# A change to a kernel

A Trainium2 kernel in raw Bass. Each change is traced through the code before it is run; then its result is given, and at the end why.

## The inputs

From the reference program:

~~~python
D_MODEL = 1024
BATCH = 1
SEQ = 256
DEPTH = 2
N_META = 16
BLOCK = 128
N_A_LAYERS = DEPTH // 2
N_B_LAYERS = DEPTH - N_A_LAYERS
CONV_WIDTH = 31
N_HEADS = 8
HEAD_DIM = D_MODEL // (2 * N_HEADS)
V_DIM = 2 * HEAD_DIM
ROT_DIM = HEAD_DIM // 4
ROPE_THETA = 500000.0
PEER_HEADS = 8
PEER_KEYS = 128
PEER_EXPERTS = PEER_KEYS * PEER_KEYS
PEER_HALF = 128
PEER_QDIM = 2 * PEER_HALF
PEER_TOPK = 16
PEER_CHUNK = 128
EPS = 1e-6
N_MIXERS = 3
HEAD_DIM_2 = 64
N_HEADS_2 = D_MODEL // HEAD_DIM_2
D_FF = 4 * D_MODEL
ROPE_THETA_2 = 10000.0
NORM_EPS = 1e-6
NEG_INF = -1e30
NSA_KV_GROUPS = 4
NSA_CMP_LEN = 32
NSA_CMP_STRIDE = 16
NSA_CMP_HIDDEN = 4 * HEAD_DIM_2
NSA_SEL_LEN = 64
NSA_TOP_N = 16
NSA_WINDOW = 512
NSA_SEL_QBLOCK = 32
NSA_FORCE_BONUS = 1000.0
FOX_QBLOCK = 128
SWA_KV_HEADS = 2
SWA_WINDOW = 128
BAND_QBLOCK = 128
N_LAYERS_A = len(range(0, DEPTH, N_MIXERS))
N_LAYERS_B = len(range(1, DEPTH, N_MIXERS))
N_LAYERS_C = len(range(2, DEPTH, N_MIXERS))
def setup_inputs(seed=0):
    out = dict(first_inputs(seed))
    for name, value in second_inputs(seed + 1).items():
        if name != "x":
            out[name + "_2"] = value
    return out
def setup_inputs(seed=0):
    import zlib
    import numpy as np
    out = dict(_drawn_inputs(seed))
    spreads = {}
    factors = {'a_norm_g': 8.0,
     'a_pw1_b': 3.706,
     'a_ln_g': 5.103,
     'a_ln_b': 3.687,
     'kv_norm_g': 6.938,
     'b_norm_g': 8.0,
     'b_lambda_k2': 3.258,
     'b_subln_g': 7.771,
     'f_norm_g': 8.0,
     'f_wq': 3.143,
     'f_subkey1': 3.248,
     'f_subkey2': 3.227,
     'f_u': 3.524,
     'f_v': 3.118,
     'final_norm_g': 5.728}
    for name, (base, spread) in spreads.items():
        noise = np.random.default_rng([zlib.crc32(name.encode()), seed]).standard_normal(out[name].shape)
        drawn = base * np.exp(spread * noise) if base else spread * noise
        out[name] = jnp.asarray(drawn.astype(out[name].dtype))
    for name, factor in factors.items():
        out[name] = (out[name] * factor).astype(out[name].dtype)
    return out
~~~

## The kernel

This version passes the check below. Parts that the changes do not touch are left out, as marked.

~~~python
from contextlib import ExitStack
import numpy as np
import concourse.bass as bass
from concourse import mybir
F32 = mybir.dt.float32
F32R = mybir.dt.float32r
U32 = mybir.dt.uint32
I32 = mybir.dt.int32
ALU = mybir.AluOpType
ACT = mybir.ActivationFunctionType
AX_X = mybir.AxisListType.X
P = 128
D = 1024
NC = D // P
META = 16
SEQ = 256
T0 = META + SEQ
NT = SEQ // P
CONV_W = 31
EPS = 1e-6
HEADS = 8
TOPK = 16
KEYS = 128
LAM_INIT = float(0.8 - 0.6 * np.exp(-0.3 * 1))
NEG = -1e30
# ... lines 26 to 31 left out
NCMP = (SEQ - CMP_L) // CMP_STEP + 1
GROUPS = 4
SCALE = 0.125
# ... lines 35 to 38 left out
NCAND = sum(na * nb for _, na, nb in CAND_ROWS)
# ... lines 40 to 56 left out
STAGES = [
# ... lines 58 to 65 left out
    ("dense", dict(chunks=2 * KEYS - EARLY[0], what="peer", tokens=SEQ, n=KEYS, early=EARLY[0], layer=0, meta=True,
                   finals=NC, joined=True)),
# ... lines 68 to 77 stand in the diff
    ("peer_select", dict(layer=1, tokens=SEQ)),
    ("dense", dict(chunks=2 * KEYS - EARLY[1], what="peer", tokens=SEQ, n=KEYS, early=EARLY[1], layer=1, finals=NC,
                   joined=True)),
# ... lines 81 to 94 left out
    ("norm", dict(gain="norm_g_2", gi=6, tokens=SEQ, squares=NC, of="halves", joined=True)),
    ("dense", dict(chunks=2 * FFC, what="mlp", tokens=SEQ, n=FFC, early=0, layer=0, gi=7, squares=NC, joined=True)),
    ("norm_add", dict(finals=NC // 2, joined=True)),
# ... lines 98 to 109 stand in the diff
        bars += not q.get("joined")
        squares_n += q.get("squares", 0)
# ... lines 112 to 118 left out
        rope_chunks += {"kv_proj": 8, "q_proj": 8, "nsa_proj": 14}.get(kind, 0)
        if kind == "dense":
# ... lines 121 to 129 stand in the diff
            picks += NT
        out.append(s)
# ... lines 132 to 135 left out
def build_program(nc, dram, spill, meta_dram, out):
    stages = lay_out_stages()
    with ExitStack() as ctx:
        def sb(name, shape, dt=F32):
            return ctx.enter_context(nc.sbuf_tensor(name, shape, dt))
        def sem(name):
            return ctx.enter_context(nc.semaphore(name))
        h = sb("h", [P, NC, T0])
        x_hi = sb("x_hi", [P, NC, T0], F32R)
        x_lo = sb("x_lo", [P, NC, T0], F32R)
# ... lines 146 to 159 left out
        small = sb("small", [P, 96])
# ... lines 161 to 166 left out
        arena = sb("arena", [P, ARENA])
        banks = ctx.enter_context(nc.psum_tensor("banks", [P, 8, 512], F32))
        cols = {}
        at = 0
# ... lines 171 to 173 left out
        ident, mean_w, iota = cols["ident"], cols["mean_w"], cols["iota"]
# ... lines 175 to 208 left out
        pv.at = max(pv.at, pq.at)
# ... lines 210 to 213 left out
        first = dict(tk, hit=hit0, code=pv(HEADS, NCAND), posf=pv(HEADS, TOPK), ex=pv(HEADS, TOPK))
# ... lines 215 to 217 left out
        pv.at = P * KEYS
        second = dict(tk, hit=pv(HEADS * TOPK, NCAND), code=pv(HEADS, NCAND), posf=pv(HEADS, TOPK), ex=pv(HEADS, TOPK))
# ... lines 220 to 235 left out
        av = Carve()
# ... lines 237 to 245 stand in the diff
        mo = o_sq.rearrange("p t n -> p (t n)").rearrange("p (c t) -> p c t", c=NC)
# ... lines 247 to 255 stand in the diff
            set_b[name] = arena[:, at:at + n]
# ... lines 257 to 261 left out
        at = cc_at
# ... lines 263 to 272 left out
        cc.at = (cc.at + 7) // 8 * 8
# ... lines 274 to 282 left out
        cc.at = max(cc.at, fz_end)
        rope_out = Carve(cc.at)(3, SEQ)
        pair_p = cc(3, 2 * SEQ)
        cc.at = (cc.at + 7) // 8 * 8
# ... lines 287 to 290 left out
        cc.at = max(cc.at, blocks_at + 2 * 2 * 2 * SEQ)
# ... lines 292 to 299 left out
        v_at = 4 * NC * SEQ
        fox_v_hi, fox_v_lo = rounded("fox_v_hi", v_at, 2, 8, 2, P), rounded("fox_v_lo", cmp_at, 2, 8, 2, P)
# ... lines 302 to 308 stand in the diff
        cmp_pT_hi = rounded("cmp_pT_hi", cmp_at + 128 + 2 * NC * P, 2, SEQ)
        cmp_pT_lo = rounded("cmp_pT_lo", cmp_at + 128 + 2 * NC * P + 2 * SEQ, 2, SEQ)
        decay = nc.alloc_sbuf_tensor_at("decay", [16, 2, 2 * SEQ], F32R, offset=arena_from + 4 * decay_at)
        pair_row_max, pair_neg_max, pair_row_sum, pair_coef_ = (att_small[:, i] for i in range(4))
# ... lines 313 to 325 stand in the diff
        x_scaled, x_hi_ready, x_lo_ready = sem("x_scaled"), sem("x_hi_ready"), sem("x_lo_ready")
# ... lines 327 to 360 left out
        raw_ready, rot_ready, cos_ready, rope_done = (sem(n) for n in ("raw_ready", "rot_ready", "cos_ready", "rope_done"))
# ... lines 362 to 367 left out
        act_ready, gated_ready = sem("act_ready"), sem("gated_ready")
# ... lines 369 to 375 stand in the diff
        pair_scored, pair_max, pair_exp, pair_coef = (sem(n) for n in ("pair_scored", "pair_max", "pair_exp", "pair_coef"))
        pair_scaled, pair_scaled_pool, pair_turned = (sem(n) for n in ("pair_scaled", "pair_scaled_pool", "pair_turned"))
        pair_hi, pair_lo, pair_weighed, out_hi, out_lo = (sem(n) for n in (
# ... lines 379 to 422 left out
            def mark(self, ins):
                ins.then_inc(self.sem, 1)
                self.n += 1
                return self.n
            def join(self, n=None):
                self.eng.wait_ge(self.sem, self.n if n is None else n)
            def link(self, ins):
                self.mark(ins)
                self.join()
# ... lines 432 to 497 left out
        def block_rows(eng, kv):
            src = (kcT, vcT)[kv]
            dst = blocks[kv].rearrange("p l (g c) -> p l g c", g=GROUPS)
            for g in range(GROUPS):
                rows = slice(64 * (g % 2), 64 * (g % 2) + 64)
                tokens = src[rows, g // 2].rearrange("p (c l f) -> p l f c", l=8, f=2)
                for par in range(2):
                    for half in range(2):
                        ins = eng.tensor_tensor(
                            dst[64 * par:64 * par + 64, 8 * half:8 * half + 8, g],
# ... lines 508 to 539 stand in the diff
                sp.dma_start(h[:, 2 * j:2 * j + 2, :], dram["x"][:, 2 * j:2 * j + 2]).then_inc(x_landed[j], 16)
# ... lines 541 to 597 left out
                def store(k, i=None):
                    sp.wait_ge(early_act_ready, plus(e0 + k + 1, i, 4))
                    sp.dma_start(spill[bass.ds(plus(k, i, 4), 1), :, 0:s["tokens"]].rearrange("a p n -> (a p) n"),
                                 early_act[:, k % 4, 0:s["tokens"]]).then_inc(spill_stored[k % 4], 16)
# ... lines 602 to 633 left out
        def _(pe):
# ... lines 635 to 638 left out
            def project(n, bank, tokens, i=None, x_run=None, parts=None):
                tk_ = tok_slice(tokens)
                for half in range(2):
                    pe.wait_ge(lo_ready, plus(2 * n + half + 1, i, 16))
                    for c in range(4):
                        cc_ = 4 * half + c
                        if x_run is not None:
                            pe.wait_ge(x_lo_ready, NC * x_run + cc_ + 1)
                        if parts is not None:
                            pe.wait_ge(parts[0], parts[1] + cc_ + 1)
                        mm = three(banks[:, bank, 0:tokens], lambda w: w[:, half_of(n, half), c * P:(c + 1) * P],
                                   x_hi[:, cc_, tk_], x_lo[:, cc_, tk_], cc_ == 0, cc_ == NC - 1)
                    mm.then_inc(half_used, 1)
# ... lines 652 to 680 left out
            def norm_twice(s):
# ... lines 682 to 688 left out
                spread_rstd(s["su0"] + 2, SEQ, rstd2_col, SEQ).then_inc(rstd_spread, 2)
# ... lines 690 to 699 left out
            def proj(s, tokens):
# ... lines 701 to 707 stand in the diff
# ... lines 708 to 714 left out
                tiles = peer_token_tiles(s["tokens"])
# ... lines 716 to 743 left out
                def turn(i):
                    pe.wait_ge(tile_picks, s["pt0"] + (len(tiles) if i else 1))
                    if i:
                        pe.wait_ge(picks_stored, s["pk0"] + i)
                    elif len(tiles) > NT:
                        pe.wait_ge(meta_x_ready, 1)
                    for j, src in enumerate((pk["k1"], pk["k2"], pk["gate"].rearrange("p a b -> p (a b)"))):
                        mm = pe.transpose(banks[:, 4, j * P:(j + 1) * P], src, ident)
                    mm.then_inc(picks_turned, 1)
# ... lines 753 to 892 left out
            def attend_pairs(s, units):
# ... lines 894 to 925 left out
                def turn(u):
                    pe.wait_ge(pair_scaled, p0 + u + 1)
                    pe.wait_ge(pair_scaled_pool, p0 + u + 1)
                    if u >= 2:
                        pe.wait_ge(pair_lo, p0 + u - 1)
                    for n, at in enumerate((SEQ + P, 0, SEQ)):
                        mm = pe.transpose(banks[:, 2 + u % 2, n * P:(n + 1) * P], pair_p[:, u % 3, at:at + P], ident)
                    mm.then_inc(pair_turned, 1)
                def weigh(u):
                    un = units[u]
                    pe.wait_ge(pair_lo, p0 + u + 1)
                    if un["first"] and un["chunk"] >= 2:
                        pe.wait_ge(out_lo, o0 + un["chunk"] - 1)
                    o = banks[:, 4 + un["chunk"] % 2, 0:SEQ]
                    first = un["first"]
                    if not fox and un["last"]:
                        if u == 3:
                            pe.wait_ge(cmp_pT_ready, 1)
                        pair, r = un["chunk"] // 4, un["chunk"] % 4
                        for v, p in ((vc_hi, cmp_pT_hi), (vc_hi, cmp_pT_lo), (vc_lo, cmp_pT_hi)):
                            pe.matmul(o, v[:, pair, r], p[:, pair], start=False, stop=False, skip_group_check=True)
                    for kt, (vh, vl) in enumerate(un["v"]):
                        at = SEQ if kt == 0 else 0
                        ph, pl = (pair_pT[:, u % 2, i, at:at + SEQ] for i in range(2))
                        for n, (v, p) in enumerate(((vh, ph), (vh, pl), (vl, ph))):
                            mm = pe.matmul(o, v, p, start=first, stop=un["last"] and kt == 1 and n == 2, skip_group_check=True)
                            first = False
                    mm.then_inc(pair_weighed, 1)
# ... lines 954 to 957 left out
                for u in range(len(units) + 3):
# ... lines 959 to 962 left out
                    if 2 <= u < len(units) + 2:
# ... lines 964 to 1012 stand in the diff
                        pe.wait_ge(bank_free, s["bf0"] + m - 3)
                    project(s["n0"] + m, m % 4, SEQ, x_run=s["x0"] - 1 if m == 0 else None)
# ... lines 1015 to 1020 left out
            for s in stages:
# ... lines 1022 to 1033 left out
                    proj_keep(s)
# ... lines 1035 to 1047 stand in the diff
            steps = Steps(act, act_step)
            def square(dst, src, n=1):
                act.activation(dst, src, ACT.Square).then_inc(squares_ready, n)
            def load_root_table():
                act.activation(small[:, 2:3], eps, ACT.Sqrt)
# ... lines 1053 to 1058 left out
            def norm_twice_roots(s):
                act.wait_ge(sum_ready, s["su0"] + 2)
# ... lines 1061 to 1152 left out
                tiles, e0 = peer_token_tiles(s["tokens"]), s["e0"]
# ... lines 1154 to 1161 left out
                    act.wait_ge(tile_scores, s["pt0"] + i + 1)
# ... lines 1163 to 1174 left out
                def store(g):
                    act.wait_ge(spread_summed, s["gg0"] + g + 1)
                    act.activation(arena[:, 256 * g:256 * (g + 1)], banks[:, g % 4, 0:256], ACT.Copy).then_inc(spread_stored, 1)
                def exps(i):
                    act.wait_ge(tops_ready, s["pt0"] + i + 1)
                    ex = tile_tk[i]["ex"]
                    act.activation(ex, ex, ACT.Exp).then_inc(exps_ready, 1)
# ... lines 1182 to 1338 left out
            def attend_pairs(s, units):
# ... lines 1340 to 1347 left out
                def exps(u):
                    act.wait_ge(pair_max, p0 + u + 1)
                    if u >= 3:
                        act.wait_ge(pair_turned, p0 + u - 2)
                    for t, n in enumerate((P, SEQ)):
                        ins = act.activation(pair_p[:, u % 3, t * SEQ:t * SEQ + n], banks[:, u % 2, t * SEQ:t * SEQ + n], ACT.Exp,
                                             bias=pair_neg_max[:, u % 3, t:t + 1], scale=SCALE,
                                             accum_out=pair_row_sum[:, u % 3, t:t + 1])
                    ins.then_inc(pair_exp, 1)
                def round_turned(u):
# ... lines 1358 to 1360 left out
                    act.activation(pair_pT[:, u % 2, 0, P:2 * SEQ], banks[:, 2 + u % 2, 0:3 * P], ACT.Copy).then_inc(pair_hi, 1)
                def round_out(u):
                    c = units[u]["chunk"]
                    act.wait_ge(pair_weighed, p0 + u + 1)
                    act.activation(x_hi[:, c, META:T0], banks[:, 4 + c % 2, 0:SEQ], ACT.Copy).then_inc(out_hi, 1)
                for u in range(len(units) + 4):
# ... lines 1367 to 1372 left out
                    if 2 <= u < len(units) + 2:
# ... lines 1374 to 1414 stand in the diff
                    act.wait_ge(half_used, 2 * (s["n0"] + m + 1))
                    dst = q_hi[:, m] if m < 8 else k_hi[:, m - 8]
                    act.activation(dst, banks[:, m % 4, 0:SEQ], ACT.Copy).then_inc(qk_hi, 1)
# ... lines 1418 to 1420 left out
                act.activation(fz[0:16, 2], fz[0:16, 1], ACT.Ln, bias=1.0).then_inc(forget_abs, 1)
                for m in range(16, 24):
                    follow(split_hi, act, s["n0"] + m)
                    if m == 18:
                        act.wait_ge(decay_split, 1)
                        act.activation(decay[:, 0].rearrange("p (a t) -> p a t", a=2),
                                       fz[0:16, 4].unsqueeze(1).broadcast_to([16, 2, SEQ]), ACT.Copy).then_inc(decay_hi, 1)
# ... lines 1428 to 1437 left out
            for s in stages:
# ... lines 1439 to 1449 left out
                elif kind == "q_proj":
# ... lines 1451 to 1463 stand in the diff
            steps = Steps(dve, dve_step)
# ... lines 1465 to 1527 left out
            def proj_add(s):
                tk_ = tok_slice(s["tokens"])
                for m in range(8):
# ... lines 1531 to 1533 left out
                    if s["bias"]:
                        ins = dve.scalar_tensor_tensor(out=dst, in0=src, scalar=vec("a_pw2_b", 0, m), in1=dst,
# ... lines 1536 to 1556 left out
                tiles = peer_token_tiles(s["tokens"])
                def tops(i):
                    t0, n = tiles[i]
                    k, nh, tk = s["pt0"] + i, tile_heads(t0), tile_tk[i]
# ... lines 1561 to 1563 left out
                    top16(P, lambda m: tile_scores_sb[i][:, m], tk["vals"], tk["idx"], tk["rest"], 2 * nh)\
# ... lines 1565 to 1579 left out
                        dve.wait_ge(tile_scores, s["pt0"] + len(tiles))
# ... lines 1581 to 1586 left out
                    k, nh, tk = s["pt0"] + i, tile_heads(t0), tile_tk[i]
# ... lines 1588 to 1737 left out
            def kv_proj(s):
# ... lines 1739 to 1741 left out
                dve.wait_ge(x_lo_ready, NC * b["x0"])
# ... lines 1743 to 1749 left out
            def q_proj(s):
                for j in range(2):
                    steps.link(dve.tensor_tensor(lam_tmp[:, j], lam_vecs[:, 2 * j], lam_vecs[:, 2 * j + 1], ALU.mult))
                dve.reduce_sum(lam_sum, lam_tmp, AX_X).then_inc(lam_sums, 1)
                rope(s, 8, SEQ, lambda m: qT[:, m], set_b["rope_sin"][:, META:T0])
# ... lines 1755 to 1760 stand in the diff
# ... lines 1761 to 1775 left out
            def nsa_compress(s):
# ... lines 1777 to 1800 left out
            def attend_pairs(s, units):
# ... lines 1802 to 1828 left out
                def maxima(u):
                    dve.wait_ge(pair_scored, p0 + u + 1)
                    steps.link(dve.reduce_max(pair_row_max[:, u % 3], banks[:, u % 2, :].rearrange("p (t k) -> p t k", t=2), AX_X))
                    dve.tensor_scalar(pair_neg_max[:, u % 3], pair_row_max[:, u % 3], -SCALE, None, ALU.mult).then_inc(pair_max, 1)
# ... lines 1833 to 1855 left out
                for u in range(len(units) + 4):
# ... lines 1857 to 1864 left out
                    if 2 <= u < len(units) + 2:
# ... lines 1866 to 1917 stand in the diff
                    hi, lo = (q_hi[:, m], q_lo[:, m]) if m < 8 else (k_hi[:, m - 8], k_lo[:, m - 8])
                    dve.wait_ge(qk_hi, m + 1)
                    dve.tensor_tensor(lo, banks[:, m % 4, 0:SEQ], hi.bitcast(F32), ALU.subtract).then_inc(bank_free, 1)
# ... lines 1921 to 1926 left out
                dve.tensor_scalar(fz[0:16, 4], fz[0:16, 2], -1.0 / SCALE, None, ALU.mult).then_inc(decay_split, 1)
# ... lines 1928 to 1950 left out
            for s in stages:
# ... lines 1952 to 1956 left out
# ... lines 1957 to 1963 stand in the diff
                    for m in range(s["chunks"]):
# ... lines 1965 to 1968 left out
# ... lines 1969 to 1975 stand in the diff
            steps = Steps(pool, pool_step)
            def remainder(s):
                tk_ = tok_slice(s.get("tokens", T0))
                for c in range(NC):
                    pool.wait_ge(x_hi_ready, NC * s["x0"] + c + 1)
                    pool.tensor_tensor(x_lo[:, c, tk_], squares[:, c, tk_], x_hi[:, c, tk_].bitcast(F32), ALU.subtract)\
                        .then_inc(x_lo_ready, 1)
            def presum(s):
                tk_ = tok_slice(s.get("tokens", SEQ))
                for c in range(1, NC - 2):
                    pool.wait_ge(squares_ready, s["sq0"] + c + 1)
                    ins = pool.tensor_tensor(squares[:, 0, tk_], squares[:, 0, tk_], squares[:, c, tk_], ALU.add)
# ... lines 1988 to 1990 left out
            def norm_add(s):
# ... lines 1992 to 2022 left out
            def peer_topk(s):
                tiles = peer_token_tiles(s["tokens"])
                def codes(i):
# ... lines 2026 to 2032 left out
                    for a, na, nb in CAND_ROWS:
                        o = tk["code"][:, :, at:at + na * nb].rearrange("p h (a b) -> p h a b", b=nb)
                        ins = pool.tensor_tensor(o, f[:, :, 0, a:a + na].unsqueeze(3).broadcast_to([P, nh, na, nb]),
# ... lines 2036 to 2038 left out
                def hits(i):
                    k, tk = s["pt0"] + i, tile_tk[i]
# ... lines 2041 to 2043 left out
                    for hd in range(HEADS):
                        code = tk["code"][:, hd].unsqueeze(1).broadcast_to([P, TOPK, NCAND])
                        ins = pool.tensor_tensor(hit4[:, hd], hit4[:, hd], code, ALU.mult)
# ... lines 2047 to 2143 left out
def rope_constants(rotated, half, theta, n_tokens, first=0):
# ... lines 2145 to 2158 left out
    ident = np.eye(P, dtype=np.float32)
    iota = np.broadcast_to(np.arange(P, dtype=np.float32), (P, P))
    tri = np.where(q[None, :] <= q[:, None], 0.0, NEG).astype(np.float32)
# ... lines 2162 to 2172 left out
    return tuple(np.ascontiguousarray(x, dtype=np.float32) for x in (a, b, cc))
def kernel(**inputs):
# ... lines 2175 to 2184 left out
    arrays = {}
# ... lines 2186 to 2191 left out
    arrays["const_c"] = np.concatenate([
        arrays["const_c"], nsa[:, 2560:2608].reshape(NC, P, 48).transpose(1, 0, 2).reshape(P, -1),
        fox[:, 3072:3088].reshape(NC, P, 16).transpose(1, 0, 2).reshape(P, -1)], axis=1)
# ... lines 2195 to 2201 stand in the diff
    pos = g["nsa_cmp_pos_2"][0].reshape(2, 16, 2, 64).transpose(3, 0, 2, 1)
    arrays["cmp_pos"] = np.concatenate([pos, pos], axis=0)
# ... lines 2204 to 2236 left out
    for (kind, k), a in streams.items():
# ... lines 2238 to 2245 left out
~~~

## The check

Each version is built for the chip and then run in the instruction-level simulator with its race detector on. The run must end, and the outputs must be finite and agree with the reference within bounds. A version can fail by a data race, a semaphore race, a deadlock, NaN or inf, wrong values, a read of memory that it has not written, or a refusal by the build. The simulator fills memory that was never written with NaN and refuses most reads of bytes that still belong to an earlier tile. The race detector takes semaphore waits and drains, with what follows from them, as order. Queue order serves between TensorE's matmuls and transposes, except in the row-tile case below; on another engine it does not order a compute instruction's write after an earlier compute instruction's read, whatever the distance. It also counts as data races, when nothing orders them, two engines on one PSUM bank and 32-partition quadrant, reads included; two matmuls from different row tiles of one tiling mode into one bank and quadrant; and two Pool instructions in which different Q7 cores both read or both write the same 16 partitions, the cores being counted from each operand's start partition. A wait on an engine's compute instruction covers its earlier compute instructions. Most reads of SBUF or PSUM bytes last written under another tensor's name are refused, padding included.

## Change 1, to the kernel above

~~~diff
--- before.py
+++ after.py
@@ -68,10 +68,8 @@
     ("norm", dict(gain="kv_norm_g", gi=0, tokens=T0, squares=NC, of="pairs", joined=True)),
     ("kv_proj", dict(chunks=16, joined=True)),
     ("norm", dict(gain="b_norm_g", gi=0, tokens=SEQ, of="same", joined=True)),
-    ("q_proj", dict(chunks=8)),
-    ("diff_attn", dict()),
-    ("subln", dict()),
-    ("turn_out", dict()),
+    ("q_proj", dict(chunks=8, joined=True)),
+    ("diff_attn", dict(joined=True)),
     ("proj_add", dict(chunks=8, src="ot", bias=False, tokens=SEQ, squares=NC, joined=True)),
     ("norm", dict(gain="f_norm_g", gi=1, tokens=SEQ, of="added", joined=True)),
     ("peer_query", dict(chunks=16, layer=1, tokens=SEQ)),
@@ -98,12 +96,12 @@
 ]
 def lay_out_stages():
     out, n, seen = [], 0, {}
-    bank_frees = rope_chunks = dense_steps = fused_steps = units = peer_tiles = gate_groups = early = picks = 0
+    bank_frees = rope_chunks = dense_steps = fused_steps = peer_tiles = gate_groups = early = picks = 0
     pairs = pair_chunks = 0
     bars = squares_n = sums = presums = finals = pool_finals = kept = x_runs = 0
     for at, (kind, q) in enumerate(STAGES):
         s = dict(q, kind=kind, at=at, n0=n, k=seen.get(kind, 0), bf0=bank_frees, r0=rope_chunks, d0=dense_steps, a0=fused_steps, e0=early,
-                 u0=units, pt0=peer_tiles, gg0=gate_groups, pk0=picks, bar=bars, sq0=squares_n, su0=sums, ps0=presums, hf0=finals, hp0=pool_finals,
+                 pt0=peer_tiles, gg0=gate_groups, pk0=picks, bar=bars, sq0=squares_n, su0=sums, ps0=presums, hf0=finals, hp0=pool_finals,
                  mo0=kept, x0=x_runs, p0=pairs, o0=pair_chunks)
         seen[kind] = s["k"] + 1
         n += q.get("chunks", 0)
@@ -121,9 +119,8 @@
             dense_steps += q["n"]
             fused_steps += q["n"] - q["early"]
             early += q["early"]
-        units += {"diff_attn": 16}.get(kind, 0)
         pairs += {"nsa_attn": 32, "fox_attn": 16}.get(kind, 0)
-        pair_chunks += NC if kind in ("nsa_attn", "fox_attn") else 0
+        pair_chunks += NC if kind in ("diff_attn", "nsa_attn", "fox_attn") else 0
         if kind == "peer_select":
             peer_tiles += len(peer_token_tiles(q["tokens"]))
             gate_groups += SEQ // 2
@@ -237,9 +234,11 @@
         qT = av(NC, SEQ)
         kT = av(NC, T0)
         v_tok = av(3, D)
-        probs = av(2, 3 * T0)
-        probsT = av(2, 1024)
+        probs = av(3, 2, T0)
+        probsT = av(2, 3 * P)
+        square_out = av(P)
         o_tok = av(NT, D)
+        av.at = max(av.at, 4 * NC * SEQ + 32 * P + 2 * SEQ + P)
         raw = av(2, T0)
         rot = av(2, T0)
         o_sq = av(NT, D)
@@ -247,9 +246,10 @@
         cb_at = av.at
         const_b = av(sum(n for _, n in CONST_B))
         lam_vecs = av(4, 64)
-        subln_gain = av(P)
+        subln_gain = av(1)
         lam_tmp = av(2, 64)
-        lam_mix = av(P)
+        recips = av(2 * HEADS, 2)
+        ratios = av(2 * HEADS)
         set_b = {}
         at = cb_at
         for name, n in CONST_B:
@@ -302,7 +302,6 @@
         nsa_v_hi, nsa_v_lo = rounded("nsa_v_hi", v_at, 2, 2, 2, 2, P), rounded("nsa_v_lo", v_at + 16 * P, 2, 2, 2, 2, P)
         mask_r = rounded("mask_r", v_at + 32 * P, 2 * SEQ)
         ident_r = rounded("ident_r", v_at + 32 * P + 2 * SEQ, P)
-        assert v_at + 32 * P + 2 * SEQ + P <= 13024
         pair_pT = rounded("pair_pT", blocks_at, 2, 2, 2 * SEQ)
         kc_hi, kc_lo = rounded("kc_hi", cmp_at, 2, 32), rounded("kc_lo", cmp_at + 64, 2, 32)
         vc_hi, vc_lo = rounded("vc_hi", cmp_at + 128, 2, 4, P), rounded("vc_lo", cmp_at + 128 + NC * P, 2, 4, P)
@@ -313,13 +312,11 @@
         cmp_max, cmp_sum, cmp_coef = (cmp_small[:, i] for i in range(3))
         eps = small[:, 0:1]
         lam_sum, lam_exp, neg_lam = small[:, 2:4], small[:, 4:6], small[:, 6:7]
-        row_max = small[:, 8:16].rearrange("p (a m) -> p a m", a=2)
-        neg_max = small[:, 16:24].rearrange("p (a m) -> p a m", a=2)
-        row_sum = small[:, 24:36].rearrange("p (a m) -> p a m", a=3)
-        coef = small[:, 36:44].rearrange("p (a m) -> p a m", a=2)
+        row_max = small[:, 8:14].rearrange("p (a m) -> p a m", a=3)
+        neg_max = small[:, 16:22].rearrange("p (a m) -> p a m", a=3)
+        row_sum = small[:, 24:30].rearrange("p (a m) -> p a m", a=3)
         sub_ss, sub_root, sub_rstd = (small[:, 44 + 16 * i:60 + 16 * i] for i in range(3))
         scan_ones = small[0:16, 1:2]
-        o_mix = lam_mix
         chunk_landed = [sem(f"chunk_landed{i}") for i in range(CHUNK_SLOTS)]
         hi_ready, lo_ready = sem("hi_ready"), sem("lo_ready")
         half_used = sem("half_used")
@@ -369,7 +366,8 @@
         scores_ready, max_ready, exp_done, turned, turned_stored, av_done, mixed = (sem(n) for n in (
             "scores_ready", "max_ready", "exp_done", "turned", "turned_stored", "av_done", "mixed"))
         out_turned, out_hi_ready = sem("out_turned"), sem("out_hi_ready")
-        sub_squared, sub_root_ready = sem("sub_squared"), sem("sub_root_ready")
+        sub_squared, sub_root_ready, sub_scaled = sem("sub_squared"), sem("sub_root_ready"), sem("sub_scaled")
+        maps_mixed, o_kept = sem("maps_mixed"), sem("o_kept")
         rope_lo = sem("rope_lo")
         rope_hi, qk_hi, zeros_set, masks_rounded = sem("rope_hi"), sem("qk_hi"), sem("zeros_set"), sem("masks_rounded")
         v_hi_ready, decay_hi, decay_split = sem("v_hi_ready"), sem("decay_hi"), sem("decay_split")
@@ -508,32 +506,11 @@
                             tokens[:, :, par, half:half + NCMP],
                             cmp_pos[rows, kv, par, 8 * half:8 * half + 8].unsqueeze(2).broadcast_to([64, 8, NCMP]), ALU.add)
             return ins
-        def attention_units(kind):
-            units = []
-            def map_(u, i, q, k, nk, bank, col, add):
-                e = probs[:, u % 2, i * T0:i * T0 + nk]
-                return dict(q=q, k=k, nk=nk, bank=bank, col=col, add=add, e=e, i=i)
-            if kind == "diff_attn":
-                for t in range(NT):
-                    for hd in range(HEADS):
-                        u = len(units)
-                        nk = META + P * (t + 1)
-                        maps = [map_(u, c, qT[64 * c:64 * c + 64, hd, t * P:(t + 1) * P], kT[64 * c:64 * c + 64, hd, 0:nk],
-                                     nk, c, 0, [(ident, set_b["tri"], nk - P, P)]) for c in range(2)]
-                        turns, stores, vals = [], [], [[], []]
-                        full = nk // P
-                        for c in range(2):
-                            for kt in range(full + 1):
-                                kn = P if kt < full else META
-                                bank, col = (0, (c * full + kt) * P) if kt < full else (1, c * P)
-                                turns.append((maps[c]["e"][:, kt * P:kt * P + kn], kn, bank, col))
-                                vals[c].append((probsT[0:kn, u % 2, 512 * bank + col:512 * bank + col + P],
-                                                v_tok[0:kn, kt, hd * P:(hd + 1) * P]))
-                        stores = [(P, 0, 2 * full * P), (META, 1, 2 * P)]
-                        units.append(dict(kind=kind, tile=t, maps=maps, turns=turns, stores=stores, values=vals, width=P,
-                                          maxes=[(banks[:, 2 * (u % 2):2 * (u % 2) + 2, 0:nk], 0, 2)],
-                                          out=o_tok[:, t, hd * P:(hd + 1) * P], nmaps=2))
-            return units
+        def diff_unit(u):
+            t, hd = u // HEADS, u % HEADS
+            nk = META + P * (t + 1)
+            keys = [(kt * P, min(P, nk - kt * P)) for kt in range(t + 2)]
+            return t, hd, nk, keys
         @block.sync
         def _(sp):
             for j in range(NC // 2):
@@ -701,7 +678,8 @@
                 for m in range(s["chunks"]):
                     if m >= 4:
                         pe.wait_ge(bank_free, s["bf0"] + m - 3)
-                    project(s["n0"] + m, m % 4, tokens, x_run=s["x0"] - 1 if m == 0 else None)
+                    attended = (out_lo, s["o0"] - NC) if m == 0 and s.get("src") == "ot" else None
+                    project(s["n0"] + m, m % 4, tokens, x_run=s["x0"] - 1 if m == 0 and attended is None else None, parts=attended)
                 if s["kind"] == "proj_add":
                     sum_presummed(s, tokens)
             def proj_keep(s):
@@ -964,49 +942,49 @@
                         turn(u - 2)
                     if u >= 3:
                         weigh(u - 3)
-            def attend(s, units):
-                u0 = s["u0"]
+            def attend_diff(s):
+                n_units = NT * HEADS
                 def scores(u):
+                    t, hd, nk, _ = diff_unit(u)
                     if u >= 2:
-                        pe.wait_ge(exp_done, u0 + u - 1)
-                    for mp in units[u]["maps"]:
-                        o = banks[:, 2 * (u % 2) + mp["bank"], mp["col"]:mp["col"] + mp["nk"]]
-                        mm = pe.matmul(o, mp["q"], mp["k"], start=True, stop=not mp["add"], skip_group_check=True)
-                        for j, (lhsT, rhs, c0, w) in enumerate(mp["add"]):
-                            mm = pe.matmul(o[:, c0:c0 + w], lhsT, rhs, start=False, stop=j == len(mp["add"]) - 1,
-                                           skip_group_check=True)
+                        pe.wait_ge(exp_done, u - 1)
+                    for c in range(2):
+                        o, rows = banks[:, 2 * (u % 2) + c, 0:nk], slice(64 * c, 64 * c + 64)
+                        pe.matmul(o, qT[rows, hd, t * P:(t + 1) * P], kT[rows, hd, 0:nk], start=True, stop=False,
+                                  skip_group_check=True)
+                        mm = pe.matmul(o[:, nk - P:nk], ident, set_b["tri"], start=False, stop=True, skip_group_check=True)
                     mm.then_inc(scores_ready, 1)
                 def turn(u):
-                    pe.wait_ge(exp_done, u0 + u + 1)
-                    if u >= 1:
-                        pe.wait_ge(turned_stored, u0 + u)
-                    for (src, kn, bank, col) in units[u]["turns"]:
-                        mm = pe.transpose(banks[0:kn, 4 + bank, col:col + P], src, ident)
+                    pe.wait_ge(maps_mixed, u + 1)
+                    for kt, (k0, kn) in enumerate(diff_unit(u)[3]):
+                        at = kt * P if kn == P else 2 * P
+                        mm = pe.transpose(banks[0:kn, 4 + u % 2, at:at + P], probs[:, u % 3, 0, k0:k0 + kn], ident)
                     mm.then_inc(turned, 1)
                 def weigh(u):
-                    pe.wait_ge(turned_stored, u0 + u + 1)
+                    _, hd, _, keys = diff_unit(u)
+                    pe.wait_ge(turned_stored, u + 1)
                     if u >= 2:
-                        pe.wait_ge(mixed, u0 + u - 1)
-                    for i, parts in enumerate(units[u]["values"]):
-                        for j, (lhsT, v) in enumerate(parts):
-                            w = units[u]["width"]
-                            mm = pe.matmul(banks[:, 6 + u % 2, i * w:(i + 1) * w], lhsT, v, start=j == 0,
-                                           stop=j == len(parts) - 1, skip_group_check=True)
+                        pe.wait_ge(o_kept, u - 1)
+                    for kt, (k0, kn) in enumerate(keys):
+                        at = kt * P if kn == P else 2 * P
+                        mm = pe.matmul(banks[:, 6 + u % 2, 0:P], probsT[0:kn, u % 2, at:at + P], v_tok[0:kn, kt, hd * P:(hd + 1) * P],
+                                       start=kt == 0, stop=kn < P, skip_group_check=True)
                     mm.then_inc(av_done, 1)
-                for u in range(len(units) + 2):
-                    if u < len(units):
+                pe.wait_ge(rope_done, s["r0"])
+                for u in range(n_units + 3):
+                    if u < n_units:
                         scores(u)
-                    if 1 <= u <= len(units):
-                        turn(u - 1)
-                    if u >= 2:
-                        weigh(u - 2)
-            def turn_out(s):
-                for i in range(NT):
-                    for half in range(2):
-                        for c in range(4 * half, 4 * half + 4):
-                            mm = pe.transpose(banks[:, 2 * i + half, (c % 4) * P:(c % 4 + 1) * P],
-                                              o_tok[:, i, c * P:(c + 1) * P], ident)
-                        mm.then_inc(out_turned, 1)
+                    if 2 <= u < n_units + 2:
+                        turn(u - 2)
+                    if u >= 3:
+                        weigh(u - 3)
+                for half in range(2):
+                    for t in range(NT):
+                        pe.wait_ge(sub_scaled, 2 * half + t + 1)
+                        for hd in range(4 * half, 4 * half + 4):
+                            at = (hd % 2) * SEQ + t * P
+                            mm = pe.transpose(banks[:, hd // 2, at:at + P], o_tok[:, t, hd * P:(hd + 1) * P], ident)
+                    mm.then_inc(out_turned, 1)
             def fox_proj(s):
                 for m in range(16):
                     if m >= 4:
@@ -1035,13 +1013,13 @@
                 elif kind == "peer_query":
                     proj(s, s["tokens"])
                 elif kind == "diff_attn":
-                    attend(s, attention_units(kind))
+                    attend_diff(s)
                 elif kind in ("nsa_attn", "fox_attn"):
                     attend_pairs(s, pair_units(kind))
                 else:
                     dict(peer_select=peer_select, dense=dense, kv_proj=kv_proj, q_proj=q_proj,
-                         nsa_proj=nsa_proj, nsa_compress=nsa_compress, turn_out=turn_out, fox_proj=fox_proj,
-                         subln=lambda s: None, conv_taps=lambda s: None, norm_add=lambda s: None)[kind](s)
+                         nsa_proj=nsa_proj, nsa_compress=nsa_compress, fox_proj=fox_proj,
+                         conv_taps=lambda s: None, norm_add=lambda s: None)[kind](s)
                 end_stage(pe, s)
         @block.scalar
         def _(act):
@@ -1374,41 +1352,45 @@
                         round_turned(u - 2)
                     if u >= 4 and units[u - 4]["last"]:
                         round_out(u - 4)
-            def attend(s, units):
-                u0 = s["u0"]
+            def attend_diff(s):
+                n_units = NT * HEADS
+                def exps(u):
+                    nk = diff_unit(u)[2]
+                    act.wait_ge(max_ready, u + 1)
+                    if u >= 3:
+                        act.wait_ge(turned, u - 2)
+                    for c in range(2):
+                        ins = act.activation(probs[:, u % 3, c, 0:nk], banks[:, 2 * (u % 2) + c, 0:nk], ACT.Exp,
+                                             bias=neg_max[:, u % 3, c:c + 1], scale=SCALE, accum_out=row_sum[:, u % 3, c:c + 1])
+                    ins.then_inc(exp_done, 1)
                 def store(u):
-                    act.wait_ge(turned, u0 + u + 1)
+                    full = (u // HEADS + 1) * P
+                    act.wait_ge(turned, u + 1)
                     if u >= 2:
-                        act.wait_ge(av_done, u0 + u - 1)
-                    for rows, bank, width in units[u]["stores"]:
-                        ins = act.activation(probsT[0:rows, u % 2, 512 * bank:512 * bank + width],
-                                             banks[0:rows, 4 + bank, 0:width], ACT.Copy)
-                    ins.then_inc(turned_stored, 1)
-                for u in range(len(units) + 1):
-                    if u < len(units):
-                        act.wait_ge(max_ready, u0 + u + 1)
-                        if u >= 2:
-                            act.wait_ge(turned, u0 + u - 1)
-                        if u >= 3:
-                            act.wait_ge(mixed, u0 + u - 2)
-                        for mp in units[u]["maps"]:
-                            i = mp["i"]
-                            ins = act.activation(mp["e"], banks[:, 2 * (u % 2) + mp["bank"], mp["col"]:mp["col"] + mp["nk"]],
-                                                 ACT.Exp, bias=neg_max[:, u % 2, i:i + 1], scale=SCALE,
-                                                 accum_out=row_sum[:, u % 3, i:i + 1])
-                        ins.then_inc(exp_done, 1)
+                        act.wait_ge(av_done, u - 1)
+                    act.activation(probsT[:, u % 2, 0:full], banks[:, 4 + u % 2, 0:full], ACT.Copy)
+                    act.activation(probsT[0:META, u % 2, 2 * P:3 * P], banks[0:META, 4 + u % 2, 2 * P:3 * P], ACT.Copy)                       .then_inc(turned_stored, 1)
+                def square_sum(u):
+                    t, hd = diff_unit(u)[0:2]
+                    act.wait_ge(o_kept, u + 1)
                     if u >= 1:
-                        store(u - 1)
-            def subln(s):
-                act.wait_ge(sub_squared, 1)
+                        act.wait_ge(sub_squared, u)
+                    act.activation(square_out, o_tok[:, t, hd * P:(hd + 1) * P], ACT.Square, accum_out=sub_ss[:, u:u + 1]).then_inc(sub_squared, 1)
+                for u in range(n_units + 3):
+                    if u < n_units:
+                        exps(u)
+                    if u == n_units:
+                        load_root_table()
+                    if 2 <= u < n_units + 2:
+                        store(u - 2)
+                    if u >= 3:
+                        square_sum(u - 3)
+                act.wait_ge(sub_squared, n_units)
                 act.activation(sub_root, sub_ss, ACT.Sqrt, bias=eps, scale=1.0 / P).then_inc(sub_root_ready, 1)
-            def turn_out(s):
-                for i in range(NT):
-                    for half in range(2):
-                        act.wait_ge(out_turned, 4 * s["k"] + 2 * i + half + 1)
-                        act.activation(x_hi[:, 4 * half:4 * half + 4, META + i * P:META + (i + 1) * P],
-                                       banks[:, 2 * i + half, :].rearrange("p (c t) -> p c t", c=4), ACT.Copy)\
-                           .then_inc(out_hi_ready, 1)
+                for b in range(4):
+                    act.wait_ge(out_turned, b // 2 + 1)
+                    act.activation(x_hi[:, 2 * b:2 * b + 2, META:T0], banks[:, b, :].rearrange("p (c t) -> p c t", c=2), ACT.Copy,
+                                   scale=subln_gain).then_inc(out_hi, 2)
             def fox_proj(s):
                 for m in range(16):
                     follow(split_hi, act, s["n0"] + m)
@@ -1451,13 +1433,13 @@
                     rope(s, s["n0"], 8, SEQ)
                     diff_lambda()
                 elif kind == "diff_attn":
-                    attend(s, attention_units(kind))
+                    attend_diff(s)
                 elif kind in ("nsa_attn", "fox_attn"):
                     attend_pairs(s, pair_units(kind))
                 else:
                     dict(conv_in=conv_in, peer_select=peer_select, dense=dense, kv_proj=kv_proj,
-                         nsa_proj=nsa_proj, nsa_compress=nsa_compress, turn_out=turn_out, fox_proj=fox_proj,
-                         subln=subln, norm_add=lambda s: None, conv_taps=conv_taps_)[kind](s)
+                         nsa_proj=nsa_proj, nsa_compress=nsa_compress, fox_proj=fox_proj,
+                         norm_add=lambda s: None, conv_taps=conv_taps_)[kind](s)
                 end_stage(act, s)
         @block.vector
         def _(dve):
@@ -1755,6 +1737,7 @@
                 dve.wait_ge(lam_exps, 1)
                 steps.link(dve.tensor_tensor(neg_lam, lam_exp[:, 1:2], lam_exp[:, 0:1], ALU.subtract))
                 steps.link(dve.tensor_scalar(neg_lam, neg_lam, -LAM_INIT, None, ALU.add))
+                steps.link(dve.tensor_scalar(subln_gain, subln_gain, 1.0 - LAM_INIT, None, ALU.mult))
             def nsa_proj(s):
                 dve.wait_ge(consts_c_landed, 80)
                 tk_ = tok_slice(SEQ)
@@ -1866,52 +1849,49 @@
                         turned_rest(u - 2)
                     if u >= 4 and units[u - 4]["last"]:
                         out_rest(u - 4)
-            def attend(s, units):
-                u0 = s["u0"]
+            def attend_diff(s):
+                n_units = NT * HEADS
+                def maxima(u):
+                    nk = diff_unit(u)[2]
+                    dve.wait_ge(scores_ready, u + 1)
+                    steps.link(dve.reduce_max(row_max[:, u % 3], banks[:, 2 * (u % 2):2 * (u % 2) + 2, 0:nk], AX_X))
+                    dve.tensor_scalar(neg_max[:, u % 3], row_max[:, u % 3], -SCALE, None, ALU.mult).then_inc(max_ready, 1)
                 def mix(u):
-                    un = units[u]
-                    n, w = un["nmaps"], un["width"]
-                    part = lambda i: banks[:, 6 + u % 2, i * w:(i + 1) * w]
-                    cf, sums = coef[:, u % 2, 0:n], row_sum[:, u % 3, 0:n]
-                    dve.wait_ge(av_done, u0 + u + 1)
-                    steps.link(dve.reciprocal(cf, sums))
-                    steps.link(dve.tensor_tensor(cf[:, 1:2], cf[:, 1:2], neg_lam, ALU.mult))
-                    steps.link(dve.tensor_scalar(o_mix, part(1), cf[:, 1:2], None, ALU.mult))
-                    ins = dve.scalar_tensor_tensor(out=un["out"], in0=part(0), scalar=cf[:, 0:1], in1=o_mix,
-                                                   op0=ALU.mult, op1=ALU.add)
-                    ins.then_inc(mixed, 1)
-                for u in range(len(units) + 2):
-                    if u < len(units):
-                        un = units[u]
-                        dve.wait_ge(scores_ready, u0 + u + 1)
-                        if u >= 2:
-                            dve.wait_ge(exp_done, u0 + u - 1)
-                        for src, c0, n in un["maxes"]:
-                            steps.mark(dve.reduce_max(row_max[:, u % 2, c0:c0 + n], src, AX_X))
-                        steps.join()
-                        n = un["nmaps"]
-                        dve.tensor_scalar(neg_max[:, u % 2, 0:n], row_max[:, u % 2, 0:n], -SCALE, None, ALU.mult)\
-                           .then_inc(max_ready, 1)
-                    if u >= 2:
-                        mix(u - 2)
-            def subln(s):
-                o3 = o_tok.rearrange("p t (h e) -> p (t h) e", h=HEADS)
-                sq3 = o_sq.rearrange("p t (h e) -> p (t h) e", h=HEADS)
-                full = [P, NT * HEADS, P]
-                steps.link(dve.tensor_tensor(sq3, o3, o3, ALU.mult))
-                dve.reduce_sum(sub_ss, sq3, AX_X).then_inc(sub_squared, 1)
+                    nk = diff_unit(u)[2]
+                    dve.wait_ge(exp_done, u + 1)
+                    steps.link(dve.reciprocal(recips[:, u], row_sum[:, u % 3]))
+                    steps.link(dve.tensor_scalar(ratios[:, u:u + 1], recips[:, u, 1:2], row_sum[:, u % 3, 0:1], neg_lam,
+                                                 ALU.mult, ALU.mult))
+                    first, second = (probs[:, u % 3, c, 0:nk] for c in range(2))
+                    dve.scalar_tensor_tensor(out=first, in0=second, scalar=ratios[:, u:u + 1], in1=first,
+                                             op0=ALU.mult, op1=ALU.add).then_inc(maps_mixed, 1)
+                def keep_out(u):
+                    t, hd = diff_unit(u)[0:2]
+                    dve.wait_ge(av_done, u + 1)
+                    dve.tensor_scalar(o_tok[:, t, hd * P:(hd + 1) * P], banks[:, 6 + u % 2, 0:P], recips[:, u, 0:1], None, ALU.mult)\
+                       .then_inc(o_kept, 1)
+                for u in range(n_units + 3):
+                    if u < n_units:
+                        maxima(u)
+                    if 1 <= u < n_units + 1:
+                        mix(u - 1)
+                    if u >= 3:
+                        keep_out(u - 3)
                 dve.wait_ge(sub_root_ready, 1)
                 steps.link(dve.reciprocal(sub_rstd, sub_root))
-                steps.link(dve.tensor_scalar(lam_tmp.rearrange("p a b -> p (a b)"), subln_gain, 1.0 - LAM_INIT, None, ALU.mult))
-                steps.link(dve.tensor_tensor(o3, o3, sub_rstd.unsqueeze(2).broadcast_to(full), ALU.mult))
-                steps.link(dve.tensor_tensor(o3, o3, lam_tmp.rearrange("p a b -> p (a b)").unsqueeze(1).broadcast_to(full), ALU.mult))
-            def turn_out(s):
-                for i in range(NT):
-                    for half in range(2):
-                        cs, ts = slice(4 * half, 4 * half + 4), slice(META + i * P, META + (i + 1) * P)
-                        dve.wait_ge(out_hi_ready, 4 * s["k"] + 2 * i + half + 1)
-                        dve.tensor_tensor(x_lo[:, cs, ts], banks[:, 2 * i + half, :].rearrange("p (c t) -> p c t", c=4),
-                                          x_hi[:, cs, ts].bitcast(F32), ALU.subtract)
+                dve.wait_ge(o_kept, n_units)
+                for half in range(2):
+                    for t in range(NT):
+                        o = o_tok[:, t, half * 512:(half + 1) * 512].rearrange("p (h e) -> p h e", e=P)
+                        at = t * HEADS + 4 * half
+                        dve.tensor_tensor(o, o, sub_rstd[:, at:at + 4].unsqueeze(2).broadcast_to([P, 4, P]), ALU.mult)\
+                           .then_inc(sub_scaled, 1)
+                for b in range(4):
+                    dve.wait_ge(out_hi, 2 * b + 2)
+                    dve.scalar_tensor_tensor(out=x_lo[:, 2 * b:2 * b + 2, META:T0],
+                                             in0=banks[:, b, :].rearrange("p (c t) -> p c t", c=2), scalar=subln_gain,
+                                             in1=x_hi[:, 2 * b:2 * b + 2, META:T0].bitcast(F32),
+                                             op0=ALU.mult, op1=ALU.subtract).then_inc(out_lo, 2)
             def fox_proj(s):
                 for m in range(16):
                     follow(split_lo, dve, s["n0"] + m)
@@ -1957,7 +1937,7 @@
                 elif kind == "norm_add":
                     norm_add(s)
                 elif kind == "diff_attn":
-                    attend(s, attention_units(kind))
+                    attend_diff(s)
                 elif kind in ("nsa_attn", "fox_attn"):
                     attend_pairs(s, pair_units(kind))
                 elif kind in ("proj_keep", "peer_query"):
@@ -1969,7 +1949,7 @@
                 else:
                     dict(conv_in=conv_in, layernorm=layernorm, peer_select=peer_select, dense=dense,
                          kv_proj=kv_proj, q_proj=q_proj, nsa_proj=nsa_proj, nsa_compress=nsa_compress,
-                         fox_proj=fox_proj, subln=subln, proj_add=proj_add, turn_out=turn_out)[kind](s)
+                         fox_proj=fox_proj, proj_add=proj_add)[kind](s)
                 end_stage(dve, s)
         @block.gpsimd
         def _(pool):
@@ -2195,7 +2175,7 @@
     arrays["forget_b"] = g["fox_b_f_2"].reshape(16, 1)
     lam = np.stack([g[f"b_lambda_{n}"][0] for n in ("q1", "k1", "q2", "k2")])
     arrays["lam_vecs"] = np.repeat(lam[None], P, axis=0)
-    arrays["subln_gain"] = np.repeat(g["b_subln_g"], P, axis=0)
+    arrays["subln_gain"] = g["b_subln_g"].reshape(P, 1)
     w2 = g["nsa_cmp_w2_2"][0].reshape(2, 2, P, 64)
     arrays["cmp_w2"] = w2.transpose(2, 0, 1, 3)
     arrays["cmp_w2d"] = np.concatenate([w2[0], w2[0]], axis=2).transpose(1, 0, 2)
~~~

### Trace

**1. Hunks in order.**
- STAGES: `q_proj` and `diff_attn` become joined; `subln` and `turn_out` disappear.
- `lay_out_stages`: `units`/`u0` go; `pair_chunks` also grows by 8 at `diff_attn`.
- Arena: `probs` is [3,2,T0], `probsT` [2,384], `square_out` is new, and `av.at` gets a floor.
- Constants: `subln_gain` is one column; `recips` and `ratios` replace `lam_mix`.
- The 13024 assert is removed.
- `small`: three slots each for `row_max`, `neg_max`, `row_sum`.
- Semaphores: `sub_scaled`, `maps_mixed`, `o_kept` are new.
- `attention_units` becomes `diff_unit`.
- PE: `proj` waits on `out_lo`; `attend_diff` uses banks 0-7.
- ACT: `attend_diff` takes in the square sums and root, and writes `x_hi`.
- DVE: the gain is scaled in `q_proj`; `attend_diff` mixes maps, keeps outputs, scales, and writes `x_lo`.
- Dispatch tables and the host shape of `subln_gain` follow.

**2. Arena arithmetic.** `qT` 0-2048, `kT` (8·272=2176) to 4224, `v_tok` to 7296, `probs` (1632) to 8928, `probsT` (768) to 9696, `square_out` to 9824, `o_tok` to 11872. The floor is 8192+4096+512+128 = 12928, so `raw` starts there. The old sum was 7296+1632+2048+2048 = 13024, exactly the removed assert's constant. `ident_r` ends at 12928 and does not touch `raw`. Everything after moves down 96 words, so space shrinks. `small` uses 8:14, 16:22, 24:30, all below `sub_ss` at 44.

**3. Shapes.** For t=0, `nk`=144 and keys are (0,128),(128,16). For t=1, `nk`=272 and keys are (0,128),(128,128),(256,16). Transposes go to columns 0, (128), and 256 for the 16-row tail. `store` copies `full`=128 or 256 columns plus rows 0:16 of 256:384. `weigh` reads exactly those bytes, with `start` at kt=0 and `stop` at `kn < P`. No unwritten column is read.

**4. Score banks.** `scores(u)` writes banks 2(u%2)+c after `exp_done` ≥ u-1. For u=2 that is exps(0) done, and exps(0) followed `max_ready` 1, after maxima(0). Both earlier readers are closed. For u=0 and 1 the barrier is gone; its replacement is `pe.wait_ge(rope_done, s["r0"])`, with r0 = 8+8 = 16. The increments of `rope_done` are in left-out lines; its name and use put it at the end of each rotated chunk.

**5. Probability slots.** exps(3) overwrites slot 0 after `turned` ≥ 1: turn(0) waited `maps_mixed` ≥ 1, so mix(0) has read both maps and `row_sum` slot 0. The same chain holds at u=8 (turned ≥ 6) and u=15 (turned ≥ 13). `row_max` and `neg_max` slot 0 are rewritten by maxima(3), after mix(1) waited `exp_done` ≥ 2, beyond exps(0). Three slots suffice.

**6. Turn banks 4/5.** turn(2) rewrites bank 4. Is store(0) finished, given that the direct wait was removed? In PE trip 3, weigh(0) at `turned_stored` ≥ 1, runs after turn(1); turn(2) is in trip 4, hence after it. In general weigh(u-2) precedes turn(u) and waits `turned_stored` ≥ u-1. store(u) rewrites `probsT` after `av_done` ≥ u-1. Banks 6/7: weigh(2) waits `o_kept` ≥ 1. Initial use of 4-7 follows `maps_mixed` and the ACT/DVE work ahead of it.

**7. Row tiles.** The two K=64 products start on rows 0 and 64 but write different banks. The K=128 mask product and the K=16 tail use a different tile size from their bank neighbours. The race rule names row tiles of one tiling mode, so it is not met.

**8. Algebra.** ratios = (1/s1)·s0·neg_lam; first = p1·ratio + p0; `keep_out` multiplies the value product by 1/s0. The result is p0/s0 + neg_lam·p1/s1, as before. `reciprocal`, then `ratios`, are each linked before use; the Trainium skill's vector page warns that same-engine scalar reads can be stale without a semaphore, and `steps.link` supplies one.

**9. Deadlock.** Trip 4: PE scores(4) needs exps(2); turn(2) needs mix(2), in DVE trip 3 after maxima(3), which needs scores(3). weigh(1) needs store(1), in ACT trip 3 after exps(3), which needs `turned` ≥ 1. ACT square_sum(1) in trip 4 needs keep_out(1), which needs weigh(1), PE trip 4. All point backwards or to reachable work. Tail: mix(15) at u=16, turn(15) at 17, weigh(15), keep_out(15), square_sum(15) at 18. Counts all end at 16.

**10. Root-table write.** `load_root_table()` writes `small[:, 2:3]`, which is `lam_sum`'s first column. Could that race with the lambda exponential? DVE's `wait_ge(lam_exps, 1)` precedes every `max_ready`, and ACT has waited `max_ready` ≥ 16 by then. `square_out` rewrites wait `sub_squared` ≥ u, and the root waits for 16.

**11. Output.** The `sub_scaled` sequence is (half0,t0)=1, (half0,t1)=2, 3, 4; PE waits `2 * half + t + 1`. Scaling starts after the root and `o_kept` 16, so ACT has finished squaring. Heads 0-3 fill banks 0,1, with `out_turned` 1; heads 4-7 fill 2,3, with 2. ACT reads bank b after `b // 2 + 1`; DVE reads it after `out_hi` ≥ 2b+2. No two engines share a bank. After the transpose the partition is the feature within a head, so one gain column of [128,1] is right for every head. x_lo = gain·bank − x_hi. DVE's remainder reads PSUM only once, through `in0`.

**12. Gain operand.** ACT `Copy` with `scale=subln_gain` is a per-partition pointer. The ScalarE page allows scale as a [128,1] operand but also notes that Copy has its own operand handling, so a builder refusal is not excluded by anything printed. The gain is scaled and linked in `q_proj`, ahead of the first `max_ready`. Its DMA wait stands in left-out lines.

**13. Following projection.** At `proj_add`, o0=8, so the base is 0. Chunk c waits `out_lo` ≥ c+1; increments give 2,4,6,8. Chunk 0 writes bank 0 only after DVE's b=0 read, and m=0 ends after 8, so banks 1-3 are free for m=1..3. For `nsa_attn`, o0=8 offsets the printed `out_lo` wait correctly. The ACT/DVE counterparts are partly left out.

**14. Removed barriers and old arena data.** ACT's first `probs` write follows `max_ready` and `scores_ready`, thus DVE and PE history; Pool history enters through `x_lo_ready`, waited before the q projections. `x_hi` is overwritten after those products. Later peer writes follow `out_lo` through PE. Sync-engine loads that may count barriers are not visible.

**15. Weighing.** No printed line yields a fault. The riskiest new access is PE's first score write into banks 0-3 without the stage barrier, closed by `pe.wait_ge(rope_done, s["r0"])` provided the hidden increments end each rope chunk. Next is the pointer scale on Copy. The forecast is that the version passes.

Verdict before the run: it passes the check (chance of passing: 77 in 100).

### Result

The version passed the check. It also gave the right result on a Trainium2 chip.

## Why change 1 passed

A near version failed with a data race:

~~~text
RaceCondition: Single-core race (core 0)
WRITE(arena) without proper synchronization with prior op WRITE(nsa_v_lo_56) which is Pool instruction #501, but this WRITE is only synchronized with Pool instructions through #499.
Prior Instruction I-25428 :  PL Memset out=[dt.float32@nsa_v_lo_56_set:[[2048, 128], [1, 2048]]] mode=Const constant=0 
Current Instruction I-16241 : ACT Activation wait:S[half_used]>=1074 out=[dt.float32@arena_set+11872:[[32768, 128], [1, 256]]] in=[dt.float32@banks_set:[[4096, 128], [1, 256]], 0, 1, 0] func=ActivationFunctionType.Copy  update:S[raw_ready]++1
~~~

From that version to this one:

~~~diff
--- before.py
+++ after.py
@@ -239,4 +239,5 @@
         square_out = av(P)
         o_tok = av(NT, D)
+        av.at = max(av.at, 4 * NC * SEQ + 32 * P + 2 * SEQ + P)
         raw = av(2, T0)
         rot = av(2, T0)
@@ -302,5 +303,4 @@
         mask_r = rounded("mask_r", v_at + 32 * P, 2 * SEQ)
         ident_r = rounded("ident_r", v_at + 32 * P + 2 * SEQ, P)
-        assert v_at + 32 * P + 2 * SEQ + P <= 13024
         pair_pT = rounded("pair_pT", blocks_at, 2, 2, 2 * SEQ)
         kc_hi, kc_lo = rounded("kc_hi", cmp_at, 2, 32), rounded("kc_lo", cmp_at + 64, 2, 32)
~~~

The change shortens the arena front. With `av = Carve()` starting at 0, `o_tok` now ends at word 11872, where `raw` once began at 13024. Other names still cover that range: `nsa_v_lo` starts at `v_at + 16 * P` = 8192 + 2048 = 10240 and holds 2048 words, to 12288; `mask_r` ends at 12800 and `ident_r` at 12928. The line `av.at = max(av.at, 4 * NC * SEQ + 32 * P + 2 * SEQ + P)` puts `raw` at 12928, just past them.

Without it, the near version's ACT Copy writes 256 words at `arena_set+11872`, updating `raw_ready`. All 256 lie inside `nsa_v_lo`, which Pool instruction #501, a Memset, fills with zeros. The Copy is synchronized with Pool only through #499. The stage is likely `nsa_proj`, which rotates 14 chunks; the message does not name it, and the Memset's code is left out.

The deciding rule is the message's: overlapping writes by two engines need synchronization. The Trainium skill's overview page also calls unsynchronized access to the same memory a real hazard. In the kernel before the change no such wait was needed between these two writes, since `raw` at 13024 lay clear of the range. The changed version passed and was right on the chip; the near version on a chip is not run.

The trace in hindsight. The forecast was right. Step 2 decided it: `ident_r` "ends at 12928 and does not touch `raw`". It did not draw the consequence, that without the floor `raw` would start inside `nsa_v_lo`, and step 15 ranked another access riskiest.

Step 2, "Everything after moves down 96 words": `raw` does (13024 to 12928), but `subln_gain` shrinks from 128 to 1, so `lam_tmp` moves 96 + 127 = 223.

Step 11, "No two engines share a bank": PE, ACT and DVE use each of banks 0-3 in turn, ordered by `out_turned` and `out_hi`.

The pass settles step 12's doubt whether the build takes `scale=subln_gain` on Copy. Steps 4, 12, 13 and 14 leaned on left-out lines: `rope_done` increments, the gain's DMA wait, ACT/DVE counterparts, sync-engine loads.

To carry over. When a change shrinks buffers in a hand-carved arena, recompute where each later buffer starts and compare it with every fixed-offset name over the same words, including zero fills by another engine for a later stage.
